# A change to a kernel

A Trainium2 kernel in Tile. Each change is traced through the code before it is run; then its result is given, and at the end why.

## The inputs

From the reference program:

~~~python
D_MODEL = 1024
BATCH = 1
SEQ = 512
DEPTH = 2
DEC_BATCH = 1
DEC_SEQ = 64
PAST_LEN = 512
CHUNK = 64
Q_BLOCK = 128
EPS = 1e-6
N_BRANCH = 3
D_CONV = 512
CONV_W = 3
FOX_HEADS = 8
FOX_HD = 64
FOX_W = FOX_HEADS * FOX_HD
MLA_HEADS = 8
QK_NOPE = 64
QK_ROPE = 32
V_HD = 64
Q_LORA = 384
KV_LORA = 256
MLA_W = MLA_HEADS * V_HD
ROPE_THETA = 10000.0
N_MEM = 256
CA_HEADS = 4
CA_HD = 128
CA_W = CA_HEADS * CA_HD
D_FF = 2816
FFN_CONV_W = 3
IN_SPLITS = (D_CONV, D_CONV, D_CONV, FOX_W, FOX_W, FOX_W, FOX_HEADS, Q_LORA, KV_LORA, QK_ROPE, D_MODEL, D_MODEL, D_MODEL)
D_IN = 3 * D_CONV + 3 * FOX_W + FOX_HEADS + Q_LORA + KV_LORA + QK_ROPE + N_BRANCH * D_MODEL
kernel_name = 'hybrid_streaming_encoder_step'
~~~

The reference program's inputs, by name, type and shape:

~~~text
x_prompt: float32 [1, 512, 1024]
x_sample: float32 [1, 64, 1024]
cache_fox_k: float32 [2, 1, 512, 8, 64]
cache_fox_v: float32 [2, 1, 512, 8, 64]
cache_fox_logf: float32 [2, 1, 512, 8]
cache_mla_ckv: float32 [2, 1, 512, 256]
cache_mla_kr: float32 [2, 1, 512, 32]
state_conv: float32 [2, 1, 2, 512]
state_ffn_conv: float32 [2, 1, 2, 5632]
cache_mem_k: float32 [2, 1, 256, 4, 128]
cache_mem_v: float32 [2, 1, 256, 4, 128]
mem_prompt: float32 [1, 256, 1024]
w_in: float32 [2, 1024, 6824]
b_forget: float32 [2, 8]
conv_w: float32 [2, 3, 512]
g_q_lora: float32 [2, 384]
g_kv_lora: float32 [2, 256]
w_uq: float32 [2, 384, 8, 96]
w_uk: float32 [2, 256, 8, 64]
w_uv: float32 [2, 256, 8, 64]
w_conv_out: float32 [2, 512, 1024]
w_fox_out: float32 [2, 512, 1024]
w_mla_out: float32 [2, 512, 1024]
w_mix_out: float32 [2, 1024, 1024]
g_mem: float32 [2, 1024]
w_ca_q: float32 [2, 1024, 4, 128]
w_ca_k: float32 [2, 1024, 4, 128]
w_ca_v: float32 [2, 1024, 4, 128]
w_ca_o: float32 [2, 4, 128, 1024]
w_up: float32 [2, 1024, 5632]
ffn_conv_w: float32 [2, 3, 5632]
w_down: float32 [2, 2816, 1024]
g_norms: float32 [2, 6, 1024]
~~~

## The kernel

This version passes the check below. Parts that the changes do not touch are left out, as marked.

~~~python
from contextlib import ExitStack
import numpy as np
import concourse.bass as bass
import concourse.tile as tile
from concourse import mybir
from concourse._compat import with_exitstack
F32 = mybir.dt.float32
F32R = mybir.dt.float32r
BF16 = mybir.dt.bfloat16
AF = mybir.ActivationFunctionType
ALU = mybir.AluOpType
AX = mybir.AxisListType
PSUM = bass.MemoryType.PSUM
DRAM = bass.MemoryType.DRAM
P = 128
NP_, NS = 512, 64
NT = NP_ + NS
HALF = ((0, 288), (288, 576))
EPS = 1e-6
DM = 1024
DFF = 2816
NMEM = 256
MLA_SCALE = (64 + 32) ** -0.5
CA_SCALE = 128 ** -0.5
# ... lines 25 to 30 stand in the diff
G_N, G_Q, G_KV, G_MEM, CW, BF, SC, FW, SF = 0, 48, 51, 53, 61, 73, 74, 90, 222
NPAR = 398
FQ, FK, CQ, CKV, CX, CC, CB, GATE, MIX, CAQ, UP, MK, NW8 = 0, 4, 8, 11, 13, 17, 21, 25, 49, 57, 61, 105, 109
class Weights:
    def __init__(self, pieces):
        self.pieces = pieces
    def cols(self, c, n):
        hi, lo = self.pieces[c // 512]
        o = c % 512
        return hi[:, o:o + n], lo[:, o:o + n]
class Kernel:
    def __init__(self, ctx, tc, I, O, L):
        self.tc, self.nc, self.I, self.O, self.L = tc, tc.nc, I, O, L
        nc = self.nc
        e = ctx.enter_context
        self.const = e(tc.tile_pool(name="const", bufs=1))
        self.raw = e(tc.tile_pool(name="raw", bufs=3))
        self.wp = e(tc.tile_pool(name="wp", bufs=10))
        self.hp = e(tc.tile_pool(name="hp", bufs=16))
        self.xp = e(tc.tile_pool(name="xp", bufs=8))
        self.rp = e(tc.tile_pool(name="rp", bufs=1))
        self.sm = e(tc.tile_pool(name="sm", bufs=4))
        self.dram = e(tc.tile_pool(name="scr", bufs=1, space=DRAM))
        self.psum = e(tc.tile_pool(name="psum", bufs=1, space=PSUM))
        self.dtags, self.dcount = DENSE, 0
        c = self.const
        self.ident = c.tile([P, 128], F32, name="ident")
        nc.sync.dma_start(self.ident, I["cst"][:, 0:128])
        self.cos = c.tile([P, NT], F32, name="cos")
        self.sin = c.tile([P, NT], F32, name="sin")
        self.ones = c.tile([P, 128], F32, name="ones")
        nc.vector.memset(self.ones, 1.0)
        self.negh = c.tile([P, 4], F32, name="negh")
        nc.vector.memset(self.negh, -0.5)
        self.identb = c.tile([P, 128], BF16, name="identb")
        nc.vector.tensor_copy(self.identb, self.ident)
        self.masks = c.tile([P, 320], BF16, name="masks")
        mraw = self.raw.tile([P, 1024], F32, tag="raw", name="mraw")
        nc.sync.dma_start(mraw[:, 0:585], I["cst"][:, 128:713])
        nc.vector.tensor_copy(self.masks, mraw[:, 0:320])
        self.bsel = c.tile([P, 259], F32R, name="bsel")
        nc.vector.tensor_copy(self.bsel, mraw[:, 320:579])
        self.bcol = c.tile([P, 6], F32, name="bcol")
        nc.vector.tensor_copy(self.bcol, mraw[:, 579:585])
        self.causal = self.masks[:, 0:128]
        self.chunk = self.masks[:, 128:256]
        self.causal2 = self.masks[:, 256:320]
        self.x_scr = self.dram.tile([8, P, NT], F32, name="x_scr")
# ... lines 79 to 84 stand in the diff
    def bank(self, tag, shape=(P, 512)):
        return self.psum.tile(list(shape), F32, tag=tag, name="ps_" + tag, bufs={"d": 2, "S": 2, "T": 2, "o": 1, "n": 1}[tag])
    def dbank(self):
        self.dcount += 1
        return self.bank(self.dtags[self.dcount % len(self.dtags)])
    def act(self, out, in_, scale=1.0, func=AF.Copy, **k):
        self.nc.scalar.activation(out, in_, func, scale=scale, **k)
    def sub(self, out, a, b):
        self.nc.vector.tensor_tensor(out, a, b, op=ALU.subtract)
    def split(self, hi, lo, src):
        self.act(hi, src)
        self.sub(lo, src, hi.bitcast(F32))
    def split_scaled(self, hi, lo, src, scale):
        self.act(hi, src, scale=scale)
        self.nc.vector.scalar_tensor_tensor(lo, src, scale, hi.bitcast(F32), op0=ALU.mult, op1=ALU.subtract)
    def load_w(self, ap, cols):
        pieces = []
        for c0 in range(0, cols, 1024):
            n0 = min(1024, cols - c0)
            raw = self.raw.tile([P, 1024], F32, tag="raw", name="raw")
            self.nc.sync.dma_start(raw[:, :n0], ap[:, c0:c0 + n0])
            for c in range(0, n0, 512):
                n = min(512, n0 - c)
                hi = self.wp.tile([P, 512], F32R, tag="wh", name="wh")
                lo = self.wp.tile([P, 512], F32R, tag="wl", name="wl")
                self.split(hi[:, :n], lo[:, :n], raw[:, c:c + n])
                pieces.append((hi, lo))
        return Weights(pieces)
    def mm3(self, ps, w, x, first, last):
        mm = self.nc.tensor.matmul
        mm(ps, w[0], x[0], start=first, stop=False)
        mm(ps, w[0], x[1], start=False, stop=False)
        mm(ps, w[1], x[0], start=False, stop=last)
    def dense_half(self, W, c0, M, acts, a, b):
        ps = self.dbank()
        out = ps[:M, :b - a]
        KT = len(acts)
        for kt in range(KT):
            hi, lo = acts[kt]
            K = hi.shape[0]
            wh, wl = W.cols(c0 + kt * M, M)
            self.mm3(out, (wh[:K], wl[:K]), (hi[:, a:b], lo[:, a:b]), kt == 0, kt == KT - 1)
        return out
    def tok_major(self, acts, t0, n, W, c0, N):
        ps = self.dbank()
        out = ps[:n, :N]
        KT = len(acts)
        for kt in range(KT):
            hi, lo = acts[kt]
            self.mm3(out, (hi[:, t0:t0 + n], lo[:, t0:t0 + n]), W.cols(c0 + kt * N, N), kt == 0, kt == KT - 1)
# ... lines 135 to 139 left out
    def rstd(self, acc, n, dim, pool):
        nc = self.nc
        c = 96 if n % 96 == 0 else 128
        ns = n // c
        ps = self.bank("n", [P, 512])
        for j in range(ns):
            nc.tensor.matmul(ps[:c, j:j + 1], acc[:, j * c:(j + 1) * c], self.ones[:, 0:1], start=True, stop=True)
        s = self.sm.tile([P, 4], F32, tag="s", name="s")
        nc.vector.tensor_scalar(s[:c, :ns], ps[:c, :ns], 1.0 / dim, EPS, op0=ALU.mult, op1=ALU.add)
        r = self.sm.tile([P, 4], F32, tag="r", name="r")
        nc.gpsimd.tensor_tensor(r[:c, :ns], s[:c, :ns], self.negh[:c, :ns], op=ALU.pow)
        d = pool.tile([P, 288], F32, tag="nd", name="nd", bufs=1)
        nc.vector.tensor_tensor(
            d[:c, :n].rearrange("p (j c) -> p j c", c=c),
            self.ident[:c, None, :c].to_broadcast([c, ns, c]),
            r[:c, :ns, None].to_broadcast([c, ns, c]),
            op=ALU.mult,
        )
        R = self.bank("n", [P, 512])
        nc.tensor.matmul(R[:, :n], self.ones[:c, :], d[:c, :n], start=True, stop=True)
        return R[:, :n]
    def sumsq_add(self, acc, ap, first, n, pool, eng=None):
        if first:
            self.act(acc, ap, func=AF.Square)
        else:
            q = pool.tile([P, 288], F32, tag="sq", name="sq", bufs=self.nsq)
            self.act(q[:, :n], ap, func=AF.Square)
            (eng or self.nc.vector).tensor_tensor(acc, acc, q[:, :n], op=ALU.add)
    def sums(self, pool, tag, n=2, bufs=4):
        return [pool.tile([P, 288], F32, tag=tag, name=tag, bufs=bufs) for _ in range(n)]
    def square(self, out, ap):
        self.act(out, ap, func=AF.Square)
    def square_pool(self, out, ap):
        self.nc.gpsimd.tensor_tensor(out, ap, ap, op=ALU.mult)
    def sumsq8(self, accs, ap, kt, pool, np_, square=None):
        square = square or self.square
        on_pool = kt in np_
        k = int(on_pool)
        if kt == 7:
            q = pool.tile([P, 288], F32, tag="sq", name="sq", bufs=self.nsq)
            square(q, ap)
            accs.append(q)
        elif kt == (np_[0] if on_pool else min(set(range(8)) - set(np_))):
            square(accs[k], ap)
        else:
            q = pool.tile([P, 288], F32, tag="sq", name="sq", bufs=self.nsq)
            square(q, ap)
# ... lines 187 to 190 left out
    def mean_eps(self, acc):
        nc = self.nc
        ps = self.bank("T")
        for j in range(3):
            for i, t in enumerate(acc):
                nc.tensor.matmul(ps[:96, j:j + 1], t[:, j * 96:(j + 1) * 96], self.ones[:, 0:1],
                                 start=(i == 0), stop=(i == len(acc) - 1))
        s = self.sm.tile([P, 4], F32, tag="s", name="s")
        nc.vector.tensor_scalar(s[:96, 0:3], ps[:96, 0:3], 1.0 / DM, EPS, op0=ALU.mult, op1=ALU.add)
        return s
    def spread(self, r, tag, pool):
        d = pool.tile([P, 288], F32, tag="nd", name="nd", bufs=1)
        self.nc.vector.tensor_tensor(
            d[:96].rearrange("p (j c) -> p j c", c=96),
            self.ident[:96, None, :96].to_broadcast([96, 3, 96]),
            r[:96, 0:3, None].to_broadcast([96, 3, 96]),
            op=ALU.mult,
        )
        R = self.bank(tag)[:, :288]
        self.nc.tensor.matmul(R, self.ones[:96, :], d[:96], start=True, stop=True)
        return R
    def rpow(self, s):
        r = self.sm.tile([P, 4], F32, tag="r", name="r")
        self.nc.gpsimd.tensor_tensor(r[:96, 0:3], s[:96, 0:3], self.negh[:96, 0:3], op=ALU.pow)
        return r
    def apply_h(self, xs, kt, hf, g0, h):
        a, b = HALF[hf]
        g = (self.prm2 or self.prm)[:, g0 + kt:g0 + kt + 1]
        x, (hi, lo) = xs[kt][:, a:b], h[kt]
        self.act(hi[:, a:b], x, scale=g)
        self.nc.vector.scalar_tensor_tensor(lo[:, a:b], x, g, hi[:, a:b].bitcast(F32), op0=ALU.mult, op1=ALU.subtract)
    def set_rstd(self, s, hf, pool):
        a, b = HALF[hf]
        if hf == 0:
            self.rn = self.rp.tile([P, NT], F32, tag="rn", name="rn")
        self.act(self.rn[:, a:b], self.spread(self.rpow(s), "o", pool))
    def x_rstd(self, xs, hf, pool, square=None):
        a, b = HALF[hf]
        acc = self.sums(pool, "acc", 1, 2) if square or not XPOOL else self.sums(pool, "acc", bufs=3)
        for kt in range(8):
            self.sumsq8(acc, xs[kt][:, a:b], kt, pool, () if square else XPOOL, square)
        self.set_rstd(self.mean_eps(acc), hf, pool)
    def tok_rstd(self, r, n):
        nc = self.nc
        out = self.sm.tile([P, 8], F32, tag="rt", name="rt", bufs=2)
        ps = self.bank("T")
        for tt in range((n + 127) // 128):
            k = min(128, n - tt * 128)
            nc.tensor.matmul(ps[:k, tt:tt + 1], r[0:1, tt * 128:tt * 128 + k], self.ones[0:1, 0:1], start=True, stop=True)
        full = n // 128
        for a in range(0, full, 2):
            nc.vector.tensor_copy(out[:, a:a + 2], ps[:, a:a + 2])
        if n % 128:
            nc.vector.tensor_copy(out[:n % 128, full:full + 1], ps[:n % 128, full:full + 1])
        return out
    def scaled(self, out, ps, a, b):
        self.nc.vector.tensor_tensor(out, ps, self.rn[:ps.shape[0], a:b], op=ALU.mult)
    def boundary(self, xs, m, acc, hf, g1, g2, h, pool):
        nc = self.nc
        a, b = HALF[hf]
        R = self.spread(self.rpow(self.mean_eps(acc)), "n", pool)
        for kt in range(8):
            t = pool.tile([P, 288], F32, tag="nt", name="nt", bufs=3)
            nc.vector.scalar_tensor_tensor(t, m[kt][:, a:b], self.par(g1 + kt), R, op0=ALU.mult, op1=ALU.mult)
            (nc.gpsimd if kt in APOOL else nc.vector).tensor_tensor(xs[kt][:, a:b], xs[kt][:, a:b], t, op=ALU.add)
            if h is not None:
                self.apply_h(xs, kt, hf, g2, h)
        if h is not None:
            self.x_rstd(xs, hf, pool)
    def out_proj(self, load, body, evac, m, finish, pool, skew=SKEW):
        nc = self.nc
        accs = [self.sums(pool, "pacc") for _ in range(2)]
        ws = {}
# ... lines 264 to 269 left out
            self.sumsq8(accs[hf], evac(m2, ps), t, pool, OPOOL)
        for t in range(8 - skew):
            do(t, 0)
            do(t, 1)
        for t in range(8 - skew, 8):
            do(t, 0)
        finish(0, accs[0])
        for t in range(8 - skew, 8):
            do(t, 1)
        finish(1, accs[1])
    def evac_copy(self, m2, ps):
        self.act(m2, ps)
        return m2
    def skewed(self, n, load, do):
        ws = {}
        g = min(SKEW, n)
        for hf in range(2):
            for t in range(g):
                if t not in ws:
                    ws[t] = load(t)
                do(t, hf, ws[t])
        for t in range(g, n):
            w = load(t)
            do(t, 0, w)
            do(t, 1, w)
    def memory_norm(self, mt, pool):
        acc = pool.tile([P, 288], F32, tag="acc", name="acc", bufs=2)
        for kt in range(8):
            if kt == 0:
                self.nc.gpsimd.tensor_tensor(acc[:, :NMEM], mt[:, 0], mt[:, 0], op=ALU.mult)
                continue
# ... lines 301 to 333 stand in the diff
        nc.sync.dma_start(cr, I["ckv_c"][l])
        ck = []
        for kt in range(2):
            hi = pool.tile([P, 512], F32R, tag="ch", name="ch", bufs=2)
            lo = pool.tile([P, 512], F32R, tag="cl", name="cl", bufs=2)
            self.split(hi, lo, cr[:, kt])
            ck.append((hi, lo))
        W = self.load_w(I["ukv"][l, 0], 1024)
        for pr in range(4):
            ps = self.dense_half(W, pr * 256, 128, ck, 0, 512)
            k = pool.tile([P, 2, 512], F32R, tag="k", name="k", bufs=2)
            self.split(k[:, 0], k[:, 1], ps)
            nc.sync.dma_start(self.kc_scr[l][pr].rearrange("k p n -> p k n"), k.bitcast(F32))
        W = self.load_w(I["ukv"][l, 1], 1024)
        for v in range(2):
            vt = pool.tile([P, 2, 4, 256], F32R, tag="vt", name="vt", bufs=2)
            for kt in range(4):
                ps = self.tok_major(ck, kt * 128, 128, W, v * 512, 256)
                self.split_v(vt[:, :, kt].rearrange("p q (s d) -> p q s d", d=64), ps)
            nc.sync.dma_start(self.vc_scr[l][2 * v:2 * v + 2].rearrange("q p k d -> p q k d"), vt.bitcast(F32))
    def split_v(self, vt, src):
        s = src.rearrange("p (q h d) -> p q h d", h=2, d=64)
        n = src.shape[0]
        self.act(vt[:n, :, 0:4:3, :], s)
        self.sub(vt[:n, :, 1:3, :], s, vt[:n, :, 0:4:3, :].bitcast(F32))
    def softmax_rows(self, S, p, nm, sums, i, n):
        nc = self.nc
        nc.vector.tensor_reduce(nm[:, i:i + 1], S, axis=AX.X, op=ALU.max, negate=True)
        nc.scalar.activation(p, S, AF.Exp, bias=nm[:, i:i + 1], scale=1.0, accum_out=sums[:, i:i + 1])
    def attn_head(self, scores, mask, v, par, of, pool):
        nc = self.nc
        mm = nc.tensor.matmul
        nm = self.sm.tile([P, 4], F32, tag="nm", name="nm")
        sums = self.sm.tile([P, 4], F32, tag="sums", name="sums")
        rec = self.sm.tile([P, 4], F32, tag="rec", name="rec")
        ps = []
        for i in range(4):
# ... lines 371 to 375 left out
            self.softmax_rows(S[:, :n], p[:, :n], nm, sums, i, n)
            ps.append(p)
        nc.vector.reciprocal(rec, sums)
        for i in range(4):
            n = 128 * (i + 1)
            nc.vector.tensor_scalar(ps[i][:, :n], ps[i][:, :n], rec[:, i:i + 1], None, op0=ALU.mult)
# ... lines 382 to 405 left out
    def attn_sample(self, scores, mask, vc, vn, of, pool):
# ... lines 407 to 409 left out
        sums = self.sm.tile([P, 4], F32, tag="sums", name="sums")
# ... lines 411 to 413 left out
        for hf, (a, b) in enumerate(HALF):
# ... lines 415 to 419 left out
            Ss.append(S)
        nc.vector.tensor_tensor(nm[:, 2:3], nm[:, 0:1], nm[:, 1:2], op=ALU.min)
        for hf, (a, b) in enumerate(HALF):
            nc.scalar.activation(p[:, a:b], Ss[hf][:, :288], AF.Exp, bias=nm[:, 2:3], scale=1.0,
                                 accum_out=sums[:, hf:hf + 1])
        nc.vector.tensor_tensor(sums[:, 2:3], sums[:, 0:1], sums[:, 1:2], op=ALU.add)
        nc.vector.reciprocal(rec[:, 0:1], sums[:, 2:3])
        nc.vector.tensor_scalar(p, p, rec[:, 0:1], None, op0=ALU.mult)
# ... lines 428 to 432 left out
        hi = pool.tile([P, 512], F32R, tag="pth", name="pth", bufs=self.npt)
        lo = pool.tile([P, 512], F32R, tag="ptl", name="ptl", bufs=self.npt)
# ... lines 435 to 455 left out
    def forget_bias(self, l, z, pool):
        nc, I, O = self.nc, self.I, self.O
# ... lines 458 to 462 left out
        stt(a[r], z[r], -1.0, z[r], op0=ALU.mult, op1=ALU.max)
        e = t("lf_e")
        self.act(e[r], a[r], scale=-1.0, func=AF.Exp)
# ... lines 466 to 470 left out
        nc.vector.tensor_scalar(e[r], e[r], -0.5, 1.0, op0=ALU.mult, op1=ALU.add)
        nc.vector.tensor_tensor(u[r], u[r], e[r], op=ALU.mult)
# ... lines 473 to 475 left out
        nc.gpsimd.dma_start(O["lf"][l], lf[r])
# ... lines 477 to 482 left out
        for src, n in ((lf, 512), (lc, NT)):
            cum = t("cum")
            nc.vector.tensor_tensor_scan(cum[r, :n], zero[r, :n], src[r, :n], 0.0, op0=ALU.add, op1=ALU.add)
# ... lines 486 to 488 left out
            parts.append((n, ch, cl))
# ... lines 490 to 492 left out
    def bias_rows(self, n, ch, cl, g, pool):
# ... lines 494 to 505 left out
        if n == 512:
            self.act(br, place(0, 0, 512), func=AF.Identity, scale=-1.0, bias=col(1))
            self.act(bl, place(2, 0, 512), func=AF.Identity, bias=col(0))
        else:
            for a, b in HALF:
                self.act(br[:, a:b], place(0, a, b), func=AF.Identity, scale=-1.0, bias=col(1))
            ps = place(2, 512, 576)
            for k in range(2):
                self.act(bl[:, 64 * k:64 * k + 64], ps, func=AF.Identity, scale=col(2 + k), bias=col(4 + k))
        return bl, br
    def token_values(self, acts, W, c0, pool, out=None, rt=None):
        vts = []
        for tt in range(5):
            n = 128 if tt < 4 else 64
            ps = self.tok_major(acts, tt * 128, n, W, c0, 256)
            vt = pool.tile([P, 2, 4, 64], F32R, tag="v" if tt < 4 else "v4", name="vt", bufs=5 if tt < 4 else 1)
            if out is not None:
                f = pool.tile([P, 256], F32, tag="vf", name="vf", bufs=2)
                self.act(f[:n], ps, scale=rt[:n, tt:tt + 1])
                ps = f[:n]
                self.nc.gpsimd.dma_start(out[tt * 128:tt * 128 + n], f[:n])
            self.split_v(vt, ps)
            vts.append(vt)
        return vts
    def zero_q(self):
        self.qbd = []
        for i in range(2):
# ... lines 533 to 535 left out
            self.qbd.append(ts)
    def q_blockdiag(self, pr, src, scale):
        hi, lo = self.qbd[pr % 2]
        for s in (slice(0, 64), slice(64, 128)):
            self.split_scaled(hi[s, s], lo[s, s], src[s], scale)
        return hi, lo
    def fox_bias(self, l, h, pool, W=None):
        nc, I = self.nc, self.I
# ... lines 544 to 546 left out
        for a, b in HALF:
            ps = self.dense_half(W, 0, 40, h, a, b)
            self.scaled(krf[0:32, a:b], ps[0:32], a, b)
            nc.vector.tensor_tensor(z[32:40, a:b], ps[32:40], self.rn[32:40, a:b], op=ALU.mult)
# ... lines 551 to 553 left out
        nc.gpsimd.dma_start(self.O["kr"][l], krf[0:32])
        nc.gpsimd.dma_start(self.kr_scr[l], krf[0:32])
        return bias
    def fox(self, l, h, bias, ob):
        nc, tc, I, O = self.nc, self.tc, self.I, self.O
        mm = nc.tensor.matmul
        with tc.tile_pool(name=f"fox{l}", bufs=1, reuse_waits="tile") as pool:
            rt = self.tok_rstd(self.rn, NT)
            for pr in range(4):
                if pr % 2 == 0:
                    W = self.load_w(I["wv"][l, pr // 2], 2048)
                    v = self.token_values(h, W, 0, pool, out=O["fv"][l, pr // 2], rt=rt)
# ... lines 566 to 576 left out
                self.split_scaled(qh, ql, qf[:, 0:512], 0.125)
# ... lines 578 to 585 left out
                nc.gpsimd.dma_start(O["fk"][l, pr], kf)
# ... lines 587 to 599 left out
                for q in range(2):
                    hd = 2 * pr + q
                    rr = slice(64 * q, 64 * q + 64)
                    bl, br = bias[0][hd // 4]
                    b0 = 32 * (hd % 4)
# ... lines 605 to 625 left out
    def rope(self, out, src, n):
        nc = self.nc
        sh = self.xp.tile([P, NT], F32, tag="x", name="rs")
        nc.vector.stream_shuffle(sh[:n], src[:n], list(range(16, 32)) + list(range(16)))
        nc.vector.tensor_tensor(sh[:n], sh[:n], self.sin[:n], op=ALU.mult)
        nc.gpsimd.tensor_tensor(out[:n], src[:n], self.cos[:n], op=ALU.mult)
        nc.vector.tensor_tensor(out[:n], out[:n], sh[:n], op=ALU.add)
    def mla(self, l, h, oc):
        nc, tc, I, O = self.nc, self.tc, self.I, self.O
        mm = nc.tensor.matmul
        with tc.tile_pool(name=f"lat{l}", bufs=1, reuse_waits="tile") as lp:
            with tc.tile_pool(name=f"latt{l}", bufs=1, reuse_waits="tile") as pool:
                cq, ckv, krp, krs = self.latents(l, h, lp, pool)
            self.conv(l, h, self.o_scr[l][0], CONV_AT[-1])
            with tc.tile_pool(name=f"mla{l}", bufs=1, reuse_waits="tile") as pool:
                self.mla_heads(l, h, cq, ckv, krp, krs, oc, pool)
    def latents(self, l, h, lp, pool):
        nc, I, O = self.nc, self.I, self.O
        if True:
            def latent(t0, n, g0, dim, tag, out=None):
                f = [pool.tile([P, NT], F32, tag=tag + "f", name="latf", bufs=n) for i in range(n)]
                accs = [pool.tile([P, 288], F32, tag="acc", name="acc", bufs=2) for _ in range(2)]
# ... lines 648 to 655 left out
                for hf, (a, b) in enumerate(HALF):
                    R = self.rstd(accs[hf], b - a, dim, pool)
                    for i in range(n):
                        nc.vector.scalar_tensor_tensor(f[i][:, a:b], f[i][:, a:b], self.par(g0 + i), R, op0=ALU.mult, op1=ALU.mult)
# ... lines 660 to 666 left out
            ckv = latent(CKV, 2, G_KV, 256, "ckvn", out=O["ckv"][l])
# ... lines 668 to 673 left out
            for dst, src in ((krp[:, 0:512], krr[:, 0:512]), (krs[:, 0:512], cr), (krs[:, 512:], krr[:, 512:])):
                self.act(dst[0:32], src)
                self.act(dst[32:64], src)
                self.sub(dst[64:96], src, dst[0:32].bitcast(F32))
            return cq, ckv, krp, krs
    def mla_heads(self, l, h, cq, ckv, krp, krs, oc, pool):
        nc, I, O = self.nc, self.I, self.O
        mm = nc.tensor.matmul
        if True:
            Wk = self.load_w(I["ukv"][l, 0], 1024)
            Wv = self.load_w(I["ukv"][l, 1], 1024)
            for g in range(2):
# ... lines 686 to 688 left out
                for a, b in HALF:
                    ps = self.dense_half(W, 0, 128, cq, a, b)
                    self.act(qf[:, a:b], ps, scale=MLA_SCALE)
# ... lines 692 to 698 left out
                for pq in range(2):
                    pr = 2 * g + pq
                    qr = pool.tile([96, 2 * NT], F32R, tag="qr", name="qr", bufs=1)
                    for k, src in enumerate((rh, rl, rh)):
                        r = slice(32 * k, 32 * k + 32)
                        sa = src[64 * pq:64 * pq + 32].bitcast(F32)
                        sb = src[64 * pq + 32:64 * pq + 64].bitcast(F32)
# ... lines 706 to 718 left out
                    for a, b in HALF:
                        e = min(b, 512)
                        ps = self.dense_half(Wq, 0 if pq == 0 else 384, 128, cq, a, b)
                        self.split_scaled(qh[:, a:e], ql[:, a:e], ps[:, :e - a], MLA_SCALE)
# ... lines 723 to 747 left out
                           start=False, stop=last)
                    self.attn_sample(sscores, None, lambda j: vs[:, j], v[4][:64, pq].rearrange("p s d -> p (s d)"), of, pool)
                    nc.sync.dma_start(oc[pr], of)
                    if pr in CONV_AT:
                        self.conv(l, h, self.o_scr[l][0], CONV_AT[pr])
    def conv_taps(self, y, u, w0, ntap):
        stt = self.nc.vector.scalar_tensor_tensor
        self.act(y, u[:, 2:580], scale=self.par(w0 + 2 * ntap))
        stt(y, u[:, 1:579], self.par(w0 + ntap), y, op0=ALU.mult, op1=ALU.add)
        stt(y, u[:, 0:578], self.par(w0), y, op0=ALU.mult, op1=ALU.add)
    def pads(self, u, col):
        self.nc.gpsimd.tensor_copy(u[:, 0:2], self.par(col, 2))
        self.nc.gpsimd.tensor_copy(u[:, 514:516], self.par(col + 2, 2))
    def state(self, dst, u):
        self.nc.gpsimd.tensor_copy(dst[:, 0:2], u[:, 512:514])
        self.nc.gpsimd.tensor_copy(dst[:, 2:4], u[:, 578:580])
    def begin(self, h, bpool):
        nc, tc, I = self.nc, self.tc, self.I
        with tc.tile_pool(name="n0", bufs=1, reuse_waits="tile") as pool:
            mt = pool.tile([P, 8, NMEM], F32, name="mt")
            with tc.tile_pool(name="lat", bufs=1, reuse_waits="tile") as lp:
                self.cached_latents(0, lp)
                W = self.load_w(I["krff"][0], 320)
                xs = []
                for kt in range(8):
                    xs.append(self.xp.tile([P, NT], F32, tag="x", name="x"))
                    nc.sync.dma_start(xs[kt], I["xT"][kt])
                nc.sync.dma_start(mt, I["memT"])
                nc.sync.dma_start(self.cos, I["cst"][:, 713:1289])
                nc.sync.dma_start(self.sin, I["cst"][:, 1289:1865])
                for hf in range(2):
                    for kt in range(8):
# ... lines 780 to 790 stand in the diff
        with self.tc.tile_pool(name=f"fb{l}", bufs=1, reuse_waits="tile") as pool:
            bias = self.fox_bias(l, h, pool) if l else self.begin(h, pool)
            self.fox(l, h, bias, self.o_scr[l][1])
        self.mla(l, h, self.o_scr[l][2])
    def conv(self, l, h, scr, js):
        nc, O = self.nc, self.O
        for j in js:
            if j == 0:
                self.cst = self.sm.tile([P, 4, 4], F32, tag="cst", name="cst", bufs=1)
                self.rsq = self.xp.tile([P, NT], F32, tag="x", name="rsq")
                nc.vector.tensor_tensor(self.rsq, self.rn, self.rn, op=ALU.mult)
            st = self.cst
            cc = self.xp.tile([P, NT], F32, tag="x", name="cc")
            cb = self.xp.tile([P, NT], F32, tag="x", name="cb")
            u = self.xp.tile([P, 580], F32, tag="x", name="u")
            y = self.xp.tile([P, 580], F32, tag="x", name="y")
            self.pads(u, SC + 4 * j)
            W = self.w8(l, CC + j)
            for a, b in HALF:
                nc.vector.tensor_tensor(cc[:, a:b], self.dense_half(W, 0, 128, h, a, b), self.rsq[:, a:b], op=ALU.mult)
            W = self.w8(l, CX + j)
            for a, b in HALF:
                ps = self.dense_half(W, 0, 128, h, a, b)
                e = min(b, 512)
                nc.vector.tensor_tensor(u[:, a + 2:e + 2], ps[:, :e - a], cc[:, a:e], op=ALU.mult)
                if b > 512:
                    nc.vector.tensor_tensor(u[:, 516:580], ps[:, 512 - a:], cc[:, 512:], op=ALU.mult)
            W = self.w8(l, CB + j)
            for a, b in HALF:
                self.scaled(cb[:, a:b], self.dense_half(W, 0, 128, h, a, b), a, b)
            self.conv_taps(y[:, 0:578], u, CW + j, 4)
            self.state(st[:, j], u)
            nc.vector.tensor_tensor(cb[:, 0:512], cb[:, 0:512], y[:, 0:512], op=ALU.mult)
            nc.vector.tensor_tensor(cb[:, 512:], cb[:, 512:], y[:, 514:578], op=ALU.mult)
            nc.sync.dma_start(scr[j], cb)
            if j == 3:
                nc.gpsimd.dma_start(O["conv"][l], st)
    def merge(self, l, h, pool):
        nc, I, O = self.nc, self.I, self.O
# ... lines 830 to 839 left out
        mf = [pool.tile([P, NT], F32, tag="mf", name="mf", bufs=8) for _ in range(8)]
# ... lines 841 to 843 left out
        for br in range(3):
            src = []
            for j in range(4):
                f = self.xp.tile([P, NT], F32, tag="x", name="of")
                nc.sync.dma_start(f, self.o_scr[l][br][j])
                c = pair("mhl" if br == 1 else "cp")
                self.split(c[0], c[1], f)
                src.append(c)
            for j in range(8):
# ... lines 853 to 856 left out
                for a, b in HALF:
                    ps = self.dense_half(Wy, (j % 2) * 512, 128, src, a, b)
                    if br == 0:
                        nc.vector.tensor_tensor(mf[j][:, a:b], ps, sg[:, a:b], op=ALU.mult)
                    else:
                        nc.vector.tensor_tensor(tm[:, a:b], ps, sg[:, a:b], op=ALU.mult)
                        nc.gpsimd.tensor_tensor(mf[j][:, a:b], mf[j][:, a:b], tm[:, a:b], op=ALU.add)
                if br == 2:
                    c = (pool.tile([P, NT], F32R, tag="mhl", name="mh", bufs=16),
                         pool.tile([P, NT], F32R, tag="mhl", name="ml", bufs=16))
                    for a, b in HALF:
                        self.split(c[0][:, a:b], c[1][:, a:b], mf[j][:, a:b])
                    mhl.append(c)
        return mhl
    def cross(self, l, h, oh, pool):
        nc, I = self.nc, self.I
# ... lines 873 to 875 left out
        def qdo(t, hf, W):
            a, b = HALF[hf]
            ps = self.dense_half(W, 0, 128, h, a, b)
            f = pool.tile([P, 288], F32, tag="nt", name="nt", bufs=3)
            self.scaled(f, ps, a, b)
            self.split_scaled(qs[t][0][:, a:b], qs[t][1][:, a:b], f, CA_SCALE)
        self.skewed(4, lambda t: self.w8(l, CAQ + t), qdo)
        def mem(k_ap, v_ap):
            out = []
            for tag, ap in (("mk", k_ap), ("mv", v_ap)):
# ... lines 886 to 890 left out
                out.append((hi, lo))
            return out
        for pr in range(2):
            mk, mv = mem(self.mk_scr[l][2 * pr:2 * pr + 2].rearrange("h p m -> p h m"),
                         self.mv_scr[l][:, :, 256 * pr:256 * pr + 256].rearrange("t p d -> p t d"))
            for q in range(2):
                hd = 2 * pr + q
                qh, ql = qs[hd]
                nm = self.sm.tile([P, 4], F32, tag="nm", name="nm")
                sums = self.sm.tile([P, 4], F32, tag="sums", name="sums")
                rec = self.sm.tile([P, 4], F32, tag="rec", name="rec")
                ps = []
                for i2 in range(2):
                    S = self.bank("S", [P, 2, 256])
                    p = pool.tile([P, 2, 256], F32, tag="p", name="p", bufs=4)
                    for k in range(2):
                        c = slice(128 * (2 * i2 + k), 128 * (2 * i2 + k) + 128)
                        self.mm3(S[:, k], (qh[:, c], ql[:, c]), (mk[0][:, q], mk[1][:, q]), True, True)
                    nc.vector.tensor_reduce(nm[:, 2 * i2:2 * i2 + 2], S, axis=AX.X, op=ALU.max, negate=True)
                    for k in range(2):
                        i = 2 * i2 + k
                        nc.scalar.activation(p[:, k], S[:, k], AF.Exp, bias=nm[:, i:i + 1], scale=1.0,
                                             accum_out=sums[:, i:i + 1])
                    ps.append(p)
                nc.vector.reciprocal(rec, sums)
                for i in range(4):
                    nc.vector.tensor_scalar(ps[i // 2][:, i % 2], ps[i // 2][:, i % 2], rec[:, i:i + 1], None, op0=ALU.mult)
                pts = []
                for j in range(2):
# ... lines 920 to 925 left out
                    pts.append((hi, lo))
                o = self.bank("o", [P, 512])
                d = slice(128 * q, 128 * q + 128)
                for j in range(2):
                    self.mm3(o, (mv[0][:, j, d], mv[1][:, j, d]), pts[j], j == 0, j == 1)
                self.split(oh[hd][0][:, 0:512], oh[hd][1][:, 0:512], o)
            mk, mv = mem(I["mem_kc"][l, pr], I["mem_vc"][l, pr])
            nm = self.sm.tile([P, 4], F32, tag="nm", name="nm")
            sums = self.sm.tile([P, 4], F32, tag="sums", name="sums")
# ... lines 935 to 937 left out
            for q in range(2):
                qh, ql = qs[2 * pr + q]
                self.mm3(S[:64, q], (qh[:, 512:], ql[:, 512:]), (mk[0][:, q], mk[1][:, q]), True, True)
            nc.vector.tensor_reduce(nm[:64, 0:2], S[:64], axis=AX.X, op=ALU.max, negate=True)
            for q in range(2):
                nc.scalar.activation(p[:64, q], S[:64, q], AF.Exp, bias=nm[:64, q:q + 1], scale=1.0,
                                     accum_out=sums[:64, q:q + 1])
            nc.vector.reciprocal(rec[:64, 0:2], sums[:64, 0:2])
            for q in range(2):
                nc.vector.tensor_scalar(p[:64, q], p[:64, q], rec[:64, q:q + 1], None, op0=ALU.mult)
# ... lines 948 to 956 left out
            for j in range(2):
                c = slice(128 * j, 128 * j + 128)
                self.mm3(o[:, :256], (hi[:, c], lo[:, c]), (mv[0][:, j], mv[1][:, j]), j == 0, j == 1)
# ... lines 960 to 966 left out
    def ffn(self, l, h, m, xs, finish, pool):
        nc, I, O = self.nc, self.I, self.O
# ... lines 969 to 980 left out
        def done(j, us):
            ys = []
            for k in range(2):
# ... lines 984 to 987 left out
                ys.append(y)
            self.act(ys[0][:, 0:578], ys[0][:, 0:578], func=AF.Gelu_apprx_tanh)
            t = pool.tile([P, NT], F32, tag="at", name="at", bufs=1)
            nc.vector.tensor_tensor(t[:, 0:512], ys[0][:, 0:512], ys[1][:, 0:512], op=ALU.mult)
            nc.vector.tensor_tensor(t[:, 512:], ys[0][:, 514:578], ys[1][:, 514:578], op=ALU.mult)
# ... lines 993 to 1007 left out
        def down(j0, j1):
# ... lines 1009 to 1012 left out
            if j1 == 22:
                nc.gpsimd.dma_start(O["ffn"][l], st)
# ... lines 1015 to 1030 left out
            for j, (us, W) in enumerate(pre):
                emit(j, hf, W, us)
        for j, (us, W) in enumerate(pre):
            done(j, us)
        todo = list(STAGES)
        for j in range(g, 22):
            pair(j)
            if todo and j == todo[0][1]:
                down(*todo.pop(0))
        down(*todo.pop(0))
    def run(self):
        nc, tc, I, O = self.nc, self.tc, self.I, self.O
        self.prms, self.prm2 = [], None
        for l in range(self.L):
            t = self.const.tile([P, FW], F32, name=f"prm{l}")
            nc.sync.dma_start(t, I["par"][l, :, :FW])
            self.prms.append(t)
        self.npt, self.nsq = 2, 2
        self.zero_q()
        self.prm = self.prms[0]
        h = self.new_h()
        for l in range(self.L):
            self.mixers(l, h)
            with tc.tile_pool(name=f"mix{l}", bufs=1, reuse_waits="tile") as pool:
                mhl = self.merge(l, h, pool)
                m = [pool.tile([P, NT], F32, tag="mf", name="m", bufs=8) for _ in range(8)]
                xs = []
                for kt in range(8):
                    t = self.xp.tile([P, NT], F32, tag="x", name="x")
                    nc.sync.dma_start(t, (I["xT"] if l == 0 else self.x_scr)[kt])
                    xs.append(t)
                h = self.new_h()
# ... lines 1063 to 1068 stand in the diff
                self.cross(l, h, oh, pool)
                m = [pool.tile([P, NT], F32, tag="cq", name="m", bufs=8) for _ in range(8)]
                h = self.new_h()
                wy = {}
                def load_o(t):
                    if t % 2 == 0:
                        wy[0] = self.load_w(I["w4"][l, 12 + t // 2], 1024)
                    return wy[0]
                self.out_proj(load_o, lambda t, W, hf: self.dense_half(W, (t % 2) * 512, 128, oh, *HALF[hf]),
                              self.evac_copy, m,
                              lambda hf, acc: self.boundary(xs, m, acc, hf, G_N + 24, G_N + 32, h, pool), pool, skew=8)
            with tc.tile_pool(name=f"ffn{l}", bufs=1, reuse_waits="tile") as pool:
                m = [pool.tile([P, NT], F32, tag="mf", name="m", bufs=8) for _ in range(8)]
                h2 = self.new_h() if l + 1 < self.L else None
                prm = self.prms[min(l + 1, self.L - 1)]
                def finish(hf, acc):
                    a, b = HALF[hf]
                    self.prm2 = prm
                    self.boundary(xs, m, acc, hf, G_N + 40, G_N, h2, pool)
                    self.prm2 = None
                    dst = self.x_scr if h2 is not None else O["yT"]
                    for kt in range(8):
                        nc.sync.dma_start(dst[kt, :, a:b], xs[kt][:, a:b])
                self.ffn(l, h, m, xs, finish, pool)
                h = h2
            if l + 1 < self.L:
                self.prm = self.prms[l + 1]
def _tiles(W, n=128):
    K, M = W.shape
    return W.reshape(K // P, P, M // n, n).transpose(2, 1, 0, 3).reshape(M // n, P, K // P * n)
def _feat(v):
    return v.reshape(-1, P).T
def layouts(i):
    L = i["w_in"].shape[0]
# ... lines 1103 to 1105 left out
    d["memT"] = i["mem_prompt"][0].T.reshape(8, P, NMEM).transpose(1, 0, 2)
# ... lines 1107 to 1110 left out
    for l in range(L):
# ... lines 1112 to 1114 left out
        per["w8"].append(np.concatenate(
            [_tiles(w[:, s]) for s in (fq, fk, cq, ckv, cx, cc, cb, ga, gb, gc)]
            + [_tiles(i["w_mix_out"][l]), _tiles(i["w_ca_q"][l].reshape(DM, 512)), upt,
               _tiles(i["w_ca_k"][l].reshape(DM, 512))]))
        per["krff"].append(_tiles(np.concatenate([w[:, kr], w[:, ff]], axis=1), 40)[0])
        per["wv"].append(_tiles(w[:, fv], 256))
        per["wcav"].append(_tiles(i["w_ca_v"][l].reshape(DM, 512), 256))
        w4 = np.concatenate([_tiles(i[k][l].reshape(512, DM)) for k in ("w_conv_out", "w_fox_out", "w_mla_out", "w_ca_o")])
        per["w4"].append(w4.reshape(16, 2, P, 512).transpose(0, 2, 1, 3).reshape(16, P, 1024))
# ... lines 1124 to 1126 left out
        per["uq"].append(uq.reshape(3, 2, P, 384).transpose(0, 2, 1, 3).reshape(3, P, 768))
        uk = _tiles(i["w_uk"][l].reshape(256, 512)).transpose(1, 0, 2).reshape(P, 1024)
        uv = _tiles(i["w_uv"][l].reshape(256, 512), 256).transpose(1, 0, 2).reshape(P, 1024)
        per["ukv"].append(np.stack([uk, uv]))
        per["down"].append(_tiles(i["w_down"][l]))
# ... lines 1132 to 1136 left out
        per["par"].append(np.concatenate(
# ... lines 1138 to 1142 left out
    d["fox_kc"] = i["cache_fox_k"][:, 0].reshape(L, 512, 4, P).transpose(0, 2, 3, 1)
    d["fox_vc"] = i["cache_fox_v"][:, 0].reshape(L, 4, P, 4, 2, 64).transpose(0, 3, 2, 1, 4, 5)
    d["logf_c"] = i["cache_fox_logf"][:, 0].transpose(0, 2, 1)
    d["ckv_c"] = i["cache_mla_ckv"][:, 0].reshape(L, 512, 2, P).transpose(0, 3, 2, 1)
    d["kr_c"] = i["cache_mla_kr"][:, 0].transpose(0, 2, 1)
    d["mem_kc"] = i["cache_mem_k"][:, 0].reshape(L, NMEM, 2, 2, P).transpose(0, 2, 4, 3, 1)
    d["mem_vc"] = i["cache_mem_v"][:, 0].reshape(L, 2, P, 2, 256).transpose(0, 3, 2, 1, 4)
# ... lines 1150 to 1167 left out
def out_shapes(L):
    return {"yT": (8, P, NT), "fk": (L, 4, P, NT), "fv": (L, 2, NT, 256), "lf": (L, 8, NT), "ckv": (L, P, 2, NT),
            "kr": (L, 32, NT), "conv": (L, P, 4, 4), "ffn": (L, P, 44, 4), "mk": (L, 4, P, NMEM), "mv": (L, 2, P, 512)}
def results(r, L):
    def ps(a):
        return a[:, None, :NP_], a[:, None, NP_:]
    y = r["yT"].reshape(DM, NT).T
    fk = ps(r["fk"].reshape(L, 8, 64, NT).transpose(0, 3, 1, 2))
    fv = ps(r["fv"].reshape(L, 2, NT, 4, 64).transpose(0, 2, 1, 3, 4).reshape(L, NT, 8, 64))
    lf = ps(r["lf"].transpose(0, 2, 1))
    ckv = ps(r["ckv"].transpose(0, 3, 2, 1).reshape(L, NT, 256))
    kr = ps(r["kr"].transpose(0, 2, 1))
    def st(a, n):
        a = a.reshape(L, P, n, 2, 2).transpose(3, 0, 4, 2, 1).reshape(2, L, 1, 2, n * P)
        return a[0], a[1]
    conv, ffn = st(r["conv"], 4), st(r["ffn"], 44)
    mk = r["mk"].transpose(0, 3, 1, 2)[:, None]
    mv = r["mv"].reshape(L, 1, NMEM, 4, P)
    out = (y[None, :NP_], y[None, NP_:], fk[0], fv[0], lf[0], ckv[0], kr[0], conv[0], ffn[0], mk, mv,
# ... lines 1187 to 1189 left out
def hybrid_encoder(ctx: ExitStack, tc: tile.TileContext, I, O, L):
    Kernel(ctx, tc, I, O, L).run()
def kernel(**inputs):
# ... lines 1193 to 1196 left out
    L = inputs["w_in"].shape[0]
    data = layouts(inputs)
    nc = _bacc.Bacc("TRN2", target_bir_lowering=False, num_devices=1)
    I = {k: nc.dram_tensor(f"in_{k}_dram", v.shape, F32, kind="ExternalInput").ap() for k, v in data.items()}
    O = {k: nc.dram_tensor(f"out_{k}_dram", s, F32, kind="ExternalOutput").ap() for k, s in out_shapes(L).items()}
    with _tile.TileContext(nc) as tc:
        hybrid_encoder(tc, I, O, L)
    r = _run(nc, [{f"in_{k}_dram": v for k, v in data.items()}], core_ids=[0])
    return results({k: r.results[0][f"out_{k}_dram"] for k in O}, L)
~~~

## The check

Each version is built for the chip and then run in the instruction-level simulator with its race detector on. The run must end, and the outputs must be finite and agree with the reference within bounds. A version can fail by a data race, a semaphore race, a deadlock, NaN or inf, wrong values, a read of memory that it has not written, or a refusal by the build. The simulator fills memory that was never written with NaN and refuses most reads of bytes that still belong to an earlier tile. Tile gives a tile its slot at its first write; tiles of one tag take their slots in the order in which the code first writes them, while other ready work may be reordered; a deadlock over slots is found when the kernel is built.

## Change 1, to the kernel above

~~~diff
--- before.py
+++ after.py
@@ -25,6 +25,7 @@
 SKEW = 4
 CONV_AT = {11: (0,), -1: (1,), 0: (2,), 2: (3,)}
 GEARLY = 3
+LAT_AT, MEM_AT = (1,), ((0, 1), (), ())
 STAGES, NACT = ((0, 4), (4, 9), (9, 14), (14, 18), (18, 22)), 14
 APOOL, XPOOL, OPOOL = (0, 1, 2, 3), (0, 1, 2, 3, 4), (0, 1, 2, 3, 4)
 DENSE, ATTN = ("d", "d", "S", "S"), ("d", "d", "n")
@@ -79,6 +80,7 @@
         self.mk_scr = [self.dram.tile([4, P, NMEM], F32, name=f"mk_scr{l}") for l in range(L)]
         self.mv_scr = [self.dram.tile([2, P, 512], F32, name=f"mv_scr{l}") for l in range(L)]
         self.o_scr = [[self.dram.tile([4, P, NT], F32, name=f"o_scr{l}{k}") for k in range(3)] for l in range(L)]
+        self.rm_scr = self.dram.tile([P, NMEM + 8], F32, name="rm_scr")
         self.kr_scr = [self.dram.tile([32, NT], F32, name=f"kr_scr{l}") for l in range(L)]
         self.kc_scr = [self.dram.tile([4, 2, P, 512], F32, name=f"kc_scr{l}") for l in range(L)]
         self.vc_scr = [self.dram.tile([4, P, 4, 256], F32, name=f"vc_scr{l}") for l in range(L)]
@@ -301,33 +303,46 @@
             q = pool.tile([P, 288], F32, tag="sq", name="sq", bufs=self.nsq)
             self.nc.gpsimd.tensor_tensor(q[:, :NMEM], mt[:, kt], mt[:, kt], op=ALU.mult)
             self.nc.vector.tensor_tensor(acc[:, :NMEM], acc[:, :NMEM], q[:, :NMEM], op=ALU.add)
-        rm = pool.tile([P, NMEM], F32, name="rm")
-        self.act(rm, self.rstd(acc, NMEM, DM, pool))
-        return rm, self.tok_rstd(rm, NMEM)
-    def memory(self, l, mt, rm, rt, pool):
+        rm = pool.tile([P, NMEM + 8], F32, name="rm")
+        self.act(rm[:, :NMEM], self.rstd(acc, NMEM, DM, pool))
+        self.nc.vector.tensor_copy(rm[:, NMEM:NMEM + 2], self.tok_rstd(rm[:, :NMEM], NMEM)[:, 0:2])
+        return rm
+    def memory(self, l, src, rm, page, stage):
         nc, I, O = self.nc, self.I, self.O
         mn = []
         for kt in range(8):
             g = self.prms[l][:, G_MEM + kt:G_MEM + kt + 1]
-            hi = pool.tile([P, NMEM], F32R, tag="mh", name="mh", bufs=8)
-            lo = pool.tile([P, NMEM], F32R, tag="ml", name="ml", bufs=8)
-            self.split_scaled(hi, lo, mt[:, kt], g)
+            t = page()
+            hi, lo = t[:, 0:NMEM], t[:, NMEM:2 * NMEM]
+            self.split_scaled(hi, lo, src(kt), g)
             mn.append((hi, lo))
-        f = pool.tile([P, 4, NMEM], F32, tag="mf", name="mf", bufs=2)
         for hd in range(4):
             W = self.w8(l, MK + hd)
             ps = self.dense_half(W, 0, 128, mn, 0, NMEM)
-            nc.vector.tensor_tensor(f[:, hd], ps, rm, op=ALU.mult)
-        for dst in (self.mk_scr[l], O["mk"][l]):
-            nc.gpsimd.dma_start(dst.rearrange("h p m -> p h m"), f)
-        f = pool.tile([P, 2, 512], F32, tag="mf", name="mf", bufs=2)
+            f = stage()
+            nc.vector.tensor_tensor(f, ps, rm[:, :NMEM], op=ALU.mult)
+            nc.sync.dma_start(self.mk_scr[l][hd], f)
+        nc.gpsimd.dma_start(O["mk"][l], self.mk_scr[l])
         for v in range(2):
             W = self.load_w(I["wcav"][l, v], 2048)
             for tt in range(2):
                 ps = self.tok_major(mn, tt * 128, 128, W, 0, 256)
-                self.act(f[:, tt, v * 256:(v + 1) * 256], ps, scale=rt[:, tt:tt + 1])
-        for dst in (self.mv_scr[l], O["mv"][l]):
-            nc.gpsimd.dma_start(dst.rearrange("t p d -> p t d"), f)
+                f = stage()
+                self.act(f, ps, scale=rm[:, NMEM + tt:NMEM + tt + 1])
+                nc.sync.dma_start(self.mv_scr[l][tt, :, v * 256:(v + 1) * 256], f)
+        nc.gpsimd.dma_start(O["mv"][l], self.mv_scr[l])
+    def memory_again(self, l, pool):
+        rm = pool.tile([P, NMEM + 8], F32, name="rm")
+        self.nc.sync.dma_start(rm, self.rm_scr)
+        mt = []
+        for i in range(2):
+            mt.append(self.raw.tile([P, 1024], F32, tag="raw", name="raw"))
+            self.nc.sync.dma_start(mt[i].rearrange("p (k m) -> p k m", m=NMEM), self.I["memT"][:, 4 * i:4 * i + 4])
+        def page():
+            return pool.tile([P, NT], F32R, tag="cp", name="mh", bufs=8)
+        def stage():
+            return pool.tile([P, 288], F32, tag="nt", name="mf", bufs=3)[:, :NMEM]
+        self.memory(l, lambda kt: mt[kt // 4][:, kt % 4 * NMEM:kt % 4 * NMEM + NMEM], rm, page, stage)
     def cached_latents(self, l, pool):
         nc, I = self.nc, self.I
         cr = pool.tile([P, 2, 512], F32, tag="cr", name="cr", bufs=1)
@@ -780,11 +795,14 @@
                         self.apply_h(xs, kt, hf, G_N, h)
                     self.x_rstd(xs, hf, pool, self.square_pool)
                 bias = self.fox_bias(0, h, bpool, W)
-                rm, rt = self.memory_norm(mt, pool)
-                for l in range(1, self.L):
+                rm = self.memory_norm(mt, pool)
+                nc.sync.dma_start(self.rm_scr, rm)
+                for l in LAT_AT:
                     self.cached_latents(l, lp)
-                for l in range(self.L):
-                    self.memory(l, mt, rm, rt, pool)
+                for l in MEM_AT[0]:
+                    self.memory(l, lambda kt: mt[:, kt], rm,
+                                lambda: pool.tile([P, 512], F32R, tag="mh", name="mh", bufs=8),
+                                lambda: pool.tile([P, NMEM], F32, tag="mf", name="mf", bufs=4))
         self.nsq = 3
         return bias
     def mixers(self, l, h):
@@ -1063,6 +1081,8 @@
                 self.out_proj(lambda t: self.w8(l, MIX + t),
                               lambda t, W, hf: self.dense_half(W, 0, 128, mhl, *HALF[hf]), self.evac_copy, m,
                               lambda hf, acc: self.boundary(xs, m, acc, hf, G_N + 8, G_N + 16, h, pool), pool)
+                for k in MEM_AT[1 + l]:
+                    self.memory_again(k, pool)
             with tc.tile_pool(name=f"ca{l}", bufs=1, reuse_waits="tile") as pool:
                 oh = [(pool.tile([P, NT], F32R, tag="oh", name="ohh", bufs=8),
                        pool.tile([P, NT], F32R, tag="oh", name="ohl", bufs=8)) for _ in range(4)]
~~~

### Trace

1. The hunks, in order.
- Hunk 1 adds `LAT_AT = (1,)` and `MEM_AT = ((0, 1), (), ())`.
- Hunk 2 adds the DRAM tile `rm_scr`, shape [128, 264] fp32.
- Hunk 3 widens `rm` in `memory_norm` to [128, 264] and copies two columns of `tok_rstd` into it. `memory` takes `src`, `page` and `stage`; `hi` and `lo` share one tile; results go out per piece by `nc.sync.dma_start` to `mk_scr` and `mv_scr`, then DRAM to DRAM to `O["mk"]` and `O["mv"]`. `memory_again` is new.
- Hunk 4, in `begin`, adds `nc.sync.dma_start(self.rm_scr, rm)`, loops over `LAT_AT` and `MEM_AT[0]`, and sets tag "mh" to [128, 512] F32R with 8 slots and tag "mf" to [128, 256] F32 with 4 slots.
- Hunk 5, in `run`, calls `memory_again` for `k in MEM_AT[1 + l]`.

2. Which new code is traced? `DEPTH = 2` gives L = 2. `LAT_AT` yields l = 1, as `range(1, 2)` did. `MEM_AT[0]` yields 0 and 1, as `range(2)` did. In `run`, `MEM_AT[1]` and `MEM_AT[2]` are both `()`, so `memory_again` emits no instruction, and nothing reads `rm_scr`.

3. Who writes `rm`? It has `NMEM + 8` = 264 columns and two writers:
- `self.act(rm[:, :NMEM], self.rstd(acc, NMEM, DM, pool))` writes columns 0 to 255.
- `self.nc.vector.tensor_copy(rm[:, NMEM:NMEM + 2], ...[:, 0:2])` writes columns 256 and 257.

Columns 258 to 263, bytes 1032 to 1055 of each partition's row, have no writer. Every line of `memory_norm` from the allocation of `rm` to `return rm` is printed, and no memset stands among them.

4. Is the source of the copy written? `tok_rstd(rm[:, :NMEM], 256)` runs tt = 0 and 1 with k = 128, and the matmuls write `ps[:128, 0:1]` and `ps[:128, 1:2]`, each with `start=True`. Does the second start destroy column 0? The Trainium skill, page "PSUM — Partial Sum Buffer", states that the first-matmul flag clears the written-bits of the bank and leaves the data, and nothing accumulates here afterwards. `full` = 2, so one copy moves `ps[:, 0:2]` to `out[:, 0:2]`; `256 % 128` = 0 skips the tail. The slice `[:, 0:2]` reads exactly those columns. The matmul reads `r[0:1, 0:256]` after the ScalarE write, and the VectorE copy then writes other columns of `rm`, so no cycle forms. Both operands of the copy are fp32 in SBUF, which VectorE may read and write. Its VectorE neighbour is the copy into `out`, a read-after-write on a tile that Tile tracks.

5. Who reads `rm`?
- `rm[:, :NMEM]` in the `tensor_tensor` of `memory`: columns 0 to 255, written.
- `rm[:, NMEM + tt:NMEM + tt + 1]` for tt = 0 and 1: columns 256 and 257, written.
- `nc.sync.dma_start(self.rm_scr, rm)`: no slice, so 128 × 264 elements.

Does any line fill columns 258 to 263 before that DMA? The DMA directly follows `rm = self.memory_norm(mt, pool)`, and step 3 lists both writers. It is not inside the `MEM_AT` loops, so it is emitted although `memory_again` never runs. It reads 24 bytes per partition, on 128 partitions, that `rm` never wrote.

6. What do those bytes hold? `rm` lives in pool "n0", which opens early in `begin`. If its slot is fresh, the six columns hold the NaN fill, and the DMA carries them into `rm_scr`. If the slot overlaps bytes of a released tile, the simulator refuses the read. The printed lines do not give the address. By step 2 no instruction reads `rm_scr`, so the NaN cannot reach an output, which speaks against a failure by NaN in the results. The check lists a read of memory not written as a failure in its own right, and this read happens on every schedule.

7. The `page` tiles. `hi = t[:, 0:256]` and `lo = t[:, 256:512]` cover the [128, 512] tile fully. `split_scaled` writes `hi` on ScalarE, then VectorE reads `hi.bitcast(F32)` and writes `lo`, a disjoint range. Both writes are F32R outputs from compute engines. Layer 0 takes 8 tiles, kt = 0 to 7, in 8 slots. Layer 1's tile for kt = 0 waits for layer 0's first tile to be released, after the `tok_major` matmuls of v = 1, tt = 1. Can those matmuls wait on layer 1? They need weight tiles written earlier in code order, a bank and layer 0's own stage tiles, none of which depends on a layer-1 write.

8. The `stage` tiles. Each layer takes 4 for the keys and 4 for the values, 16 in all over 4 slots. Tile 0 is written whole by `tensor_tensor(f, ps, rm[:, :NMEM])`, [128, 256] with one PSUM input. Tile 4 (v = 0, tt = 0) needs a slot, and one frees once the store to `mk_scr[0][0]` completes. Tile 15 (l = 1, v = 1, tt = 1) waits at most for tile 11's store. The stores now share the sync queue with the weight loads of `load_w`. In code order each store depends only on earlier instructions. The scheduler may move a ready load ahead, but Tile gives a load its "raw" slot from the free pool when it is scheduled, so a cycle through the queue does not follow from these lines. The body of `w8` is left out.

9. The DRAM coverage. `mk_scr[l]` is [4, 128, 256], and hd = 0 to 3 write all four planes. `mv_scr[l]` is [2, 128, 512]; (tt, v) = (0,0), (1,0), (0,1), (1,1) write columns 0 to 255 and 256 to 511 of both planes. The scale column `NMEM + tt` equals the old `rt[:, tt]`, so the values are unchanged. `O["mk"][l]` and `O["mv"][l]` have the same shapes, (4, 128, 256) and (2, 128, 512).

10. Can the DRAM-to-DRAM copy read before the four stores land? The Trainium skill, page "DMA: Bandwidth & Descriptors", warns that a DMA reading what another wrote needs a wait on its completion semaphore, and that a shared queue is no substitute. `mk_scr` and `mv_scr` come from `self.dram.tile(...)`, so Tile records the read after the writes and emits that wait. The reads in `cross` get the same edges, now from the sync stores in place of the removed GpSimd ones. Both sides are F32, so no cast is involved.

11. Space. "mh" is 8 × 2048 = 16384 bytes, against 8 × 1024 twice before. "mf" is 4 × 1024 = 4096, down from 2 × 4096. `rm` grows by 32 bytes, so pool "n0" shrinks by about 4 KiB.

12. Weighing. Steps 7 to 11 close on their own lines, with only the queue order of step 8 as a remote possibility. The one certain fault is `nc.sync.dma_start(self.rm_scr, rm)`, which reads columns 258 to 263 of `rm` with no writer, in `begin`, on every schedule. A pass remains possible if the slot is fresh and a DMA of NaN fill into an unread scratch tile goes unreported. The forecast is a failure at that DMA by a read of unwritten memory.

Verdict before the run: it reads memory that it has not written, or goes out of bounds (chance of passing: 30 in 100).

### Result

The version read memory that it had not written, or went out of bounds.

~~~text
RuntimeError: Attempt to read data for sbuf tensor rm_556 (id: 116) accessed memory that's partially uninitialized
~~~

## Trying a fix

Step 5 found this fault: the `rm_556` (id 116) of the message is `rm`, read whole by `nc.sync.dma_start(self.rm_scr, rm)` with columns 258 to 263 unwritten. Width 258 for `rm`, `rm_scr` and the `rm` of `memory_again` leaves no unwritten column anywhere.

~~~diff
--- before.py
+++ after.py
@@ -81,5 +81,5 @@
         self.mv_scr = [self.dram.tile([2, P, 512], F32, name=f"mv_scr{l}") for l in range(L)]
         self.o_scr = [[self.dram.tile([4, P, NT], F32, name=f"o_scr{l}{k}") for k in range(3)] for l in range(L)]
-        self.rm_scr = self.dram.tile([P, NMEM + 8], F32, name="rm_scr")
+        self.rm_scr = self.dram.tile([P, NMEM + 2], F32, name="rm_scr")
         self.kr_scr = [self.dram.tile([32, NT], F32, name=f"kr_scr{l}") for l in range(L)]
         self.kc_scr = [self.dram.tile([4, 2, P, 512], F32, name=f"kc_scr{l}") for l in range(L)]
@@ -304,5 +304,5 @@
             self.nc.gpsimd.tensor_tensor(q[:, :NMEM], mt[:, kt], mt[:, kt], op=ALU.mult)
             self.nc.vector.tensor_tensor(acc[:, :NMEM], acc[:, :NMEM], q[:, :NMEM], op=ALU.add)
-        rm = pool.tile([P, NMEM + 8], F32, name="rm")
+        rm = pool.tile([P, NMEM + 2], F32, name="rm")
         self.act(rm[:, :NMEM], self.rstd(acc, NMEM, DM, pool))
         self.nc.vector.tensor_copy(rm[:, NMEM:NMEM + 2], self.tok_rstd(rm[:, :NMEM], NMEM)[:, 0:2])
@@ -333,5 +333,5 @@
         nc.gpsimd.dma_start(O["mv"][l], self.mv_scr[l])
     def memory_again(self, l, pool):
-        rm = pool.tile([P, NMEM + 8], F32, name="rm")
+        rm = pool.tile([P, NMEM + 2], F32, name="rm")
         self.nc.sync.dma_start(rm, self.rm_scr)
         mt = []
~~~

The ScalarE write covers columns 0 to 255 and the VectorE copy covers 256 and 257, so the store now reads only written bytes, and both sides of each DMA have shape [128, 258]. The readers use no column past 257, and no tile grows. What remains is a second fault hidden behind the first: the DRAM-to-DRAM copies, or the order of the stage stores on the sync queue. Both looked sound in the trace, so a pass is likely. Chance of passing: 88 in 100.

The patched version passed the check.

The pass confirms that the fault is gone and that it hid no second one; the patched version was not run on a chip. This is a cure: the bytes without a writer no longer exist, no order is added, and only six unused padding columns are given up. `memory_again` is not called while `MEM_AT[1]` and `MEM_AT[2]` are `()`, so its hunk is consistent with the others but untested.

## Why change 1 failed

The deciding rule comes from the message and the check: a DMA whose source covers unwritten bytes of a tile is refused, even if the copy is never used. The earlier kernel had a 256-column `rm`, written whole, and no such DMA.

By the code, only the checker objects. The DMA stays inside `rm`, and the stale columns land in `rm_scr`, which nothing reads. A chip run: not run.

The trace in hindsight. The forecast was right. Step 5 decided it, using the writer list of step 3.

The result settles the doubt of steps 6 and 12: the read was refused as "partially uninitialized" rather than carried unreported into `rm_scr`. The failing version was already built and run, so no slot deadlock arose from steps 7 and 8. The patched version keeps the `page` and `stage` lines, the sync stores and the DRAM-to-DRAM copies, and passes in the simulator, which bears out steps 7 to 10 for that build. Step 8 left the body of `w8` open and rested in part on how the scheduler orders the queue.

To carry over. When a change widens a tile, list the columns that its writers cover and compare them with the columns that each reader covers; a tile passed unsliced, here to a DMA, is read over its whole declared width. Do this even when the destination is a scratch tile that nothing reads.
